# A change to a kernel

A Trainium2 kernel in raw Bass for eight cores. Each change is traced through the code before it is run; then its result is given, and at the end why.

## The inputs

From the reference program:

~~~python
D_MODEL = 2048
BATCH = 4
SEQ = 2048
DEPTH = 1
MEM_LEN = 256
HEAD_DIM = 128
NSA_HEADS = 8
NSA_KV_HEADS = 2
NSA_GROUP = NSA_HEADS // NSA_KV_HEADS
NSA_WIDTH = NSA_HEADS * HEAD_DIM
KV_WIDTH = NSA_KV_HEADS * HEAD_DIM
N_BRANCH = 3
CONV_WIDTH = D_MODEL - NSA_WIDTH
CONV_KERNEL = 31
CMP_LEN = 32
CMP_STRIDE = 16
SEL_BLK = 64
N_SEL = 16
WINDOW = 512
Q_BLOCK = 128
SEL_Q_CHUNK = 64
MEM_HEADS = 4
MEM_WIDTH = MEM_HEADS * HEAD_DIM
FFN_HIDDEN = -(-8 * D_MODEL // (3 * 256)) * 256
IN_SIZES = (NSA_WIDTH, KV_WIDTH, KV_WIDTH, KV_WIDTH, KV_WIDTH, KV_WIDTH, KV_WIDTH, N_BRANCH * NSA_HEADS, 2 * CONV_WIDTH)
IN_WIDTH = sum(IN_SIZES)
NEG_INF = -1e30
FORCE_BONUS = 1e3
kernel_name = 'hymba_nsa_conformer_hybrid_block'
def setup_inputs(seed: int = 0) -> dict:
    key = jax.random.key(seed)
    ks = jax.random.split(key, 40)
    f32 = jnp.float32
    def nrm(k, shape, scale):
        return jax.random.normal(k, shape, f32) * scale
    def gain(k, n):
        return 1.0 + 0.01 * jax.random.normal(k, (DEPTH, n), f32)
    L, dh = DEPTH, HEAD_DIM
    return {
        'x': nrm(ks[0], (BATCH, SEQ, D_MODEL), 1.0),
        'mem': nrm(ks[1], (BATCH, MEM_LEN, D_MODEL), 1.0),
        'norm_mix': gain(ks[2], D_MODEL),
        'w_in': nrm(ks[3], (L, D_MODEL, IN_WIDTH), D_MODEL ** -0.5),
        'gate_b': nrm(ks[4], (L, N_BRANCH * NSA_HEADS), 0.01),
        'q_norm': gain(ks[5], dh),
        'k_norm_cmp': gain(ks[6], dh),
        'k_norm_slc': gain(ks[7], dh),
        'k_norm_win': gain(ks[8], dh),
        'cmp_pos_k': nrm(ks[9], (L, CMP_LEN, dh), 0.1),
        'cmp_pos_v': nrm(ks[10], (L, CMP_LEN, dh), 0.1),
        'cmp_k_w1': nrm(ks[11], (L, CMP_LEN * dh, dh), (CMP_LEN * dh) ** -0.5),
        'cmp_k_w2': nrm(ks[12], (L, dh, dh), dh ** -0.5),
        'cmp_v_w1': nrm(ks[13], (L, CMP_LEN * dh, dh), (CMP_LEN * dh) ** -0.5),
        'cmp_v_w2': nrm(ks[14], (L, dh, dh), dh ** -0.5),
        'conv_w': nrm(ks[15], (L, CONV_KERNEL, CONV_WIDTH), CONV_KERNEL ** -0.5),
        'conv_b': nrm(ks[16], (L, CONV_WIDTH), 0.01),
        'conv_ln_g': gain(ks[17], CONV_WIDTH),
        'conv_ln_b': nrm(ks[18], (L, CONV_WIDTH), 0.01),
        'w_out': nrm(ks[19], (L, NSA_WIDTH + CONV_WIDTH, D_MODEL), (NSA_WIDTH + CONV_WIDTH) ** -0.5),
        'norm_mem_q': gain(ks[20], D_MODEL),
        'norm_mem_kv': gain(ks[21], D_MODEL),
        'w_mq': nrm(ks[22], (L, D_MODEL, MEM_WIDTH), D_MODEL ** -0.5),
        'w_mk': nrm(ks[23], (L, D_MODEL, MEM_WIDTH), D_MODEL ** -0.5),
        'w_mv': nrm(ks[24], (L, D_MODEL, MEM_WIDTH), D_MODEL ** -0.5),
        'mq_norm': gain(ks[25], dh),
        'mk_norm': gain(ks[26], dh),
        'w_mo': nrm(ks[27], (L, MEM_WIDTH, D_MODEL), MEM_WIDTH ** -0.5),
        'norm_ffn': gain(ks[28], D_MODEL),
        'w_gate': nrm(ks[29], (L, D_MODEL, FFN_HIDDEN), D_MODEL ** -0.5),
        'w_up': nrm(ks[30], (L, D_MODEL, FFN_HIDDEN), D_MODEL ** -0.5),
        'w_down': nrm(ks[31], (L, FFN_HIDDEN, D_MODEL), FFN_HIDDEN ** -0.5),
    }
~~~

## The kernel

This version passes the check below. Parts that the changes do not touch are left out, as marked.

~~~python
import numpy as np
import ml_dtypes
from contextlib import ExitStack
import concourse.bass as bass
import concourse.mybir as mybir
from concourse.bass_utils import run_bass_kernel_spmd
F32 = mybir.dt.float32
BF16 = mybir.dt.bfloat16
AF = mybir.ActivationFunctionType
ALU = mybir.AluOpType
NPBF = ml_dtypes.bfloat16
D = 2048
TQ = 1024
# ... lines 14 to 18 left out
BIG = 32768.0
NV = 129
NVC = 161
C_Q, C_KC, C_VC, C_KSL, C_VSL, C_KW, C_VW, C_G, C_U = 0, 1024, 1280, 1536, 1792, 2048, 2304, 2560, 2584
PV_NMIX, PV_NMQ, PV_NMKV, PV_NFFN = 0, 16, 32, 48
PV_QN, PV_KNC, PV_KNS, PV_KNW, PV_MQN, PV_MKN = 64, 65, 66, 67, 68, 69
# ... lines 25 to 28 left out
NPV = PV_POSV + 32
CB_CS, CB_WS, CB_TRI, CB_CM, CB_OV, CB_ID, CB_ONE = 0, 128, 256, 384, 1408, 1441, 1569
NCB = 1697
CHUNK = [256] + [512] * 7
NCH = [TQ // c for c in CHUNK]
BOFF = [16 * sum(NCH[:h]) for h in range(NH)]
BCMP = 16 * sum(NCH)
COFF = [BCMP + sum(NCH[:h]) for h in range(NH)]
# ... lines 37 to 50 stand in the diff
    n = 0
    def __init__(self, h):
        self.h = h
        Sem.n += 1
        self.id = Sem.n
class Tok:
# ... lines 57 to 76 left out
        for _, c in list(i.outs[0].ap)[1:]:
# ... lines 78 to 138 left out
class Scope:
    def __init__(self, K):
        self.K = K
        self.blocks = []
        self.bufs = []
    def close(self):
        toks = {}
        for b in self.bufs:
            for t in list(b.w.values()) + list(b.r.values()):
                _add(toks, t)
        for off, n in self.blocks:
            self.K.arena_release(off, n)
            self.K.history.append((off, off + n, toks))
        self.blocks, self.bufs = [], []
# ... lines 153 to 162 left out
class Kern:
# ... lines 164 to 171 left out
    def new_sem(self, name):
        self.nsem += 1
        return Sem(self.nc.alloc_semaphore(name=f"s{self.nsem}_{name}"))
    def buf(self, name):
        b = Buf(name, self.fence)
        if self.cur_scope is not None:
            self.cur_scope.bufs.append(b)
        self.fence_used = True
        return b
# ... lines 181 to 195 left out
    def scope(self):
        return Scope(self)
    def tile(self, S, name, shape, dt, hi=False):
        esz = 4 if dt == F32 else 2
        nel = int(np.prod(shape[1:]))
        nb = (nel * esz + 63) // 64 * 64
        for i, (o, l) in (reversed(list(enumerate(self.afree))) if hi else enumerate(self.afree)):
            if l >= nb:
                self.afree[i] = (o, l - nb) if hi else (o + nb, l - nb)
                if l == nb:
                    self.afree.pop(i)
                if hi:
                    o = o + l - nb
                break
        else:
            raise RuntimeError(f"arena OOM allocating {name} {shape} ({nb}B); free={self.afree}")
        S.blocks.append((o, nb))
        if self.fence_used:
            self.fence, self.fence_used = {}, False
        self.cur_scope = S
        for a, b, toks in self.history:
            if a < o + nb and o < b:
                for t in toks.values():
                    _add(self.fence, t)
        self.apeak = max(self.apeak, o + nb)
        v = self.arena[:, o // 2:o // 2 + nel * esz // 2]
        if dt == F32:
            v = v.bitcast(F32)
        if len(shape) == 3:
            v = v.rearrange("p (a b) -> p a b", a=shape[1])
        elif len(shape) == 4:
            v = v.rearrange("p (a b c) -> p a b c", a=shape[1], b=shape[2])
        return v
# ... lines 229 to 256 left out
    def op(self, E, fn, r=(), w=(), pw=()):
        self._waits(E, r, w, pw)
        ins = fn()
        tok = E.issue(ins)
        self._upd(tok, r, w, pw)
        return tok
    def dma(self, Q, out, in_, r=(), w=(), pw=(), owner=None, joins=False, **kw):
        if owner is None:
            owner = (list(w) + list(pw) + list(r))[0]
        if joins:
            self._waits(Q, r, (), ())
        else:
            self._waits(Q, r, w, pw)
        if owner.dsem is None:
            owner.dsem = self.new_sem("d" + owner.name)
        ins = Q.eng.dma_start(out=out, in_=in_, **kw)
        owner.dcnt += 16
        ins.then_inc(owner.dsem.h, 16)
        Q.clk = max(Q.clk, Q.at)
        Q.at = 0.0
        tok = Tok(owner.dsem, owner.dcnt, None, Q.clk + 3000.0)
        self._upd(tok, r, w, pw)
        return tok
    def mark(self, name):
        self.marks.append((name, self.PE.nins, self.ACT.nins, self.DVE.nins))
    def build(self):
        nc = self.nc
        es = self.es
        dr = lambda n, s, dt=F32: nc.dram_tensor(n, list(s), dt, kind="ExternalInput").ap()
        self.xc = dr("xc", [TC, D])
        self.memb = dr("memb", [256, D])
        self.w_g = dr("w_g", [D, 24])
        self.wblk_d = dr("wblk", [NBLK, 128, 4096])
# ... lines 290 to 296 stand in the diff
        self.bonus_d = dr("bonus", [128, 256])
        self.y = nc.dram_tensor("y", [TQ, D], F32, kind="ExternalOutput").ap()
        self.outtoks = []
        self.marks = []
        self.PE = Eng(self, nc.tensor, "pe", is_pe=True)
        self.ACT = Eng(self, nc.scalar, "act")
        self.DVE = Eng(self, nc.vector, "dve")
        self.POOL = Eng(self, nc.gpsimd, "pool")
        self.SP = Eng(self, nc.sync, "sp")
        PE, ACT, DVE, POOL, SP = self.PE, self.ACT, self.DVE, self.POOL, self.SP
        op, dma = self.op, self.dma
        self.arena_init()
        self.bank = []
        self.bankb = []
        self.pair = {}
        for i in range(8):
# ... lines 313 to 316 left out
            else:
                self.bank.append(es.enter_context(nc.psum_tensor(f"bank{i}", [128, 512], F32)))
            self.bankb.append(self.buf(f"bank{i}"))
            self.bankb[-1].excl = True
        bank, bankb = self.bank, self.bankb
        G = self.scope()
        pvec = self.tile(G, "pvec", [128, NPV], F32)
        pvb = self.buf("pvec")
        cid = self.tile(G, "cid", [128, 256], BF16)
        cidb = self.buf("cid")
# ... lines 327 to 330 left out
        MK = self.scope()
        kmnT = self.tile(MK, "kmnT", [128, 4, 256], BF16, hi=True)
        kmnTb = [self.buf(f"kmnT{h}") for h in range(4)]
        vmaug = self.tile(MK, "vmaug", [128, 2, 4, NV], BF16, hi=True)
        vmaugb = self.buf("vmaug")
        NX = 4
        S0 = self.scope()
# ... lines 338 to 344 stand in the diff
        xtok += [xload(1)]
        dma(SP, pvec[:, :], self.pvec_d, w=[pvb])
        xtok += [xload(gt) for gt in range(2, NX)]
        op(DVE, lambda: nc.vector.memset(eps[:, 0:1], 1e-6), w=[epsb])
        op(DVE, lambda: nc.vector.memset(eps[:, 1:2], 1e-5), pw=[epsb])
# ... lines 350 to 352 left out
        ones = cid[:, 128:256]
# ... lines 354 to 356 left out
        self.wq = []
# ... lines 358 to 360 left out
        def wissue(limit=None, behind=None):
            POOL.wait(behind)
# ... lines 363 to 373 left out
        self.wcur = 0
        self.wheld = []
        def wget():
            i = self.wcur
            self.wcur += 1
            wissue()
            assert i < self.wnext_issue, "weight block not issuable: too many blocks held"
            self.wheld.append(i)
            s_ = i % NSLOT
            shp = self.wq[i][1]
            return wslot[s_][:, :].rearrange("p (k n) -> p k n", k=shp[0]), wslotb[s_]
        def wrel(n=None, newest=False):
            n = len(self.wheld) if n is None else n
            for _ in range(n):
                self.wreleased.add(self.wheld.pop(-1 if newest else 0))
            wissue()
        def wready(i):
            return i < self.wnext_issue
        def wtake(i):
            wissue()
            assert wready(i)
            self.wheld.append(i)
            s_ = i % NSLOT
            shp = self.wq[i][1]
            return wslot[s_][:, :].rearrange("p (k n) -> p k n", k=shp[0]), wslotb[s_]
        def wdone(i):
            self.wheld.remove(i)
            self.wreleased.add(i)
# ... lines 402 to 408 stand in the diff
        w2 = self.tile(G, "w2", [128, 2, 128], BF16)
        w2b = self.buf("w2")
        wissue(1, xtok[1])
        wissue(4, xtok[2])
        rot_proj = Rot([0, 1, 2, 3])
# ... lines 414 to 416 left out
        def evac_engine():
            self.flip ^= 1
            return ACT if self.flip else DVE
        def copy_op(E, out, in_, r, w=(), pw=()):
            if E is ACT:
                return op(ACT, lambda: nc.scalar.copy(out=out, in_=in_), r=r, w=w, pw=pw)
            return op(E, lambda: E.eng.tensor_copy(out=out, in_=in_), r=r, w=w, pw=pw)
        def norm_tile_a(xap, xbufs, xs_, xsb_, ss_, ssb_):
            op(ACT, lambda: nc.scalar.activation(out=xs_[:, :], in_=xap, func=AF.Square, accum_out=ss_[:, 0:1]), r=xbufs, w=[xsb_, ssb_])
            op(ACT, lambda: nc.scalar.activation(out=ss_[:, 1:2], in_=ss_[:, 0:1], func=AF.Ln, scale=1.0 / D, bias=eps[:, 0:1]), r=[epsb], w=[ssb_])
            op(ACT, lambda: nc.scalar.activation(out=ss_[:, 2:3], in_=ss_[:, 1:2], func=AF.Exp, scale=-0.5), w=[ssb_])
            op(DVE, lambda: nc.vector.tensor_scalar(out=xs_[:, :], in0=xap, scalar1=ss_[:, 2:3], scalar2=None, op0=ALU.mult), r=list(xbufs) + [ssb_], w=[xsb_])
        def norm_tile_b(gcol, dstT, t0, dstbuf, xs_, xsb_, tail=None):
            for half in range(2):
                bi = rot_tr.next()
                bv = bank[bi][:, :].bitcast(BF16)
                for c8 in range(8):
                    c = half * 8 + c8
                    op(PE, lambda: nc.tensor.transpose(out=bv[:, c8 * 128:(c8 + 1) * 128], in_=xs_[:, c * 128:(c + 1) * 128], identity=ident), r=[xsb_, cidb], w=[bankb[bi]])
                src = bv[:, 0:1024].rearrange("p (c t) -> p c t", c=8)
                dst = dstT[:, half * 8:(half + 1) * 8, t0:t0 + 128]
                g = pvec[:, gcol + half * 8:gcol + half * 8 + 8].unsqueeze(2).broadcast_to([128, 8, 128])
                op(DVE, lambda: nc.vector.tensor_tensor(out=dst, in0=src, in1=g, op=ALU.mult), r=[bankb[bi], pvb], pw=[dstbuf])
                if tail is not None:
                    op(POOL, lambda: nc.gpsimd.tensor_copy(out=dstT[:, half * 8:(half + 1) * 8, 0:32], in_=dstT[:, half * 8:(half + 1) * 8, t0 + 96:t0 + 128]), r=[dstbuf], pw=[tail])
# ... lines 442 to 447 left out
        def pnorm(psi, n, gain_ap, gain_bufs, dst, dstb):
            j = rot_sq.next()
            ps = bank[psi]
            op(ACT, lambda: nc.scalar.activation(out=sqt[j][:, 0:n], in_=ps[:, 0:n], func=AF.Square), r=[bankb[psi]], w=[sqtb[j]])
            def tail():
                si = rot_ssq.next()
                op(PE, lambda: nc.tensor.matmul(bank[si][:, 0:n], lhsT=ones, rhs=sqt[j][:, 0:n], start=True, stop=True), r=[sqtb[j], cidb], w=[bankb[si]])
                op(ACT, lambda: nc.scalar.activation(out=rtt[j][:, 0:n], in_=bank[si][:, 0:n], func=AF.Ln, scale=1.0 / DH, bias=eps[:, 0:1]), r=[bankb[si], epsb], w=[rttb[j]])
                op(ACT, lambda: nc.scalar.activation(out=rtt[j][:, 0:n], in_=rtt[j][:, 0:n], func=AF.Exp, scale=-0.5), w=[rttb[j]])
                op(DVE, lambda: nc.vector.scalar_tensor_tensor(out=dst, in0=ps[:, 0:n], scalar=gain_ap, in1=rtt[j][:, 0:n], op0=ALU.mult, op1=ALU.mult), r=[bankb[psi], rttb[j]] + list(gain_bufs), pw=[dstb])
            self.deferred.append(tail)
# ... lines 459 to 462 left out
        def proj_fm(wt, wb, cc, actT, actbufs, t0, n):
            psi = rot_proj.next()
            for kc in range(16):
                op(PE, lambda: nc.tensor.matmul(bank[psi][:, 0:n], lhsT=wt[:, kc, cc * 128:(cc + 1) * 128], rhs=actT[:, kc, t0:t0 + n], start=(kc == 0), stop=(kc == 15)), r=[wb] + list(actbufs), w=[bankb[psi]])
            flush(0)
            return psi
        def proj_tm(wt, wb, actT, actbufs, t0, ncols, kcs=16):
            psi = rot_proj.next()
            for kc in range(kcs):
                op(PE, lambda: nc.tensor.matmul(bank[psi][:, 0:ncols], lhsT=actT[:, kc, t0:t0 + 128], rhs=wt[:, kc, 0:ncols], start=(kc == 0), stop=(kc == kcs - 1)), r=[wb] + list(actbufs), w=[bankb[psi]])
            flush(0)
            return psi
        A = self.scope()
        cbf = self.tile(A, "cbf", [128, CB_ID], BF16)
        cbb = self.buf("cbf")
        dma(SP, cbf[:, :], self.cbf_d[:, 0:CB_ID], w=[cbb])
        KnS = self.tile(A, "KnS", [128, 2, TC], BF16)
        KnW = self.tile(A, "KnW", [128, 2, TC - 512], BF16)
        KnTb = [[self.buf(f"KnT{i}_{c}") for c in range(4)] for i in range(4)]
# ... lines 482 to 484 left out
        CK = self.scope()
        kcvcT = self.tile(CK, "kcvcT", [128, 4, 16, 128], BF16)
        kcvcb = [self.buf(f"kcvc{i}") for i in range(4)]
        op(POOL, lambda: nc.gpsimd.memset(VaugS[:, :, :, 128:129], 1.0), w=Vaugb)
        op(POOL, lambda: nc.gpsimd.memset(VaugW[:, :, :, 128:129], 1.0), w=Vaugb)
        op(POOL, lambda: nc.gpsimd.memset(vmaug[:, :, :, 128:129], 1.0), w=[vmaugb])
        hT = self.tile(P1, "hT", [128, 16, 1056], BF16)
        hTb = [self.buf(f"hT{c}") for c in range(2)]
# ... lines 493 to 500 stand in the diff
        def norm_a(gt):
            xj = gt % NX
            norm_tile_a(xt[xj][:, :], [xtb[xj]], xs0[gt % 3], xs0b[gt % 3], ss0[xj], ss0b[xj])
            if gt < 2:
                SP.wait(list(wslotb[gt + 1].w.values())[0])
            if gt + NX < 18:
                xtok.append(xload(gt + NX))
# ... lines 508 to 517 stand in the diff
            t0_, hb_ = 32 + (q_ % 2) * 512, hTb[q_ % 2]
            if k_ == len(kvw):
                kvw.append(wget())
            wt, wb = kvw[k_]
            tg = q_ * 512
            if kind in ("kc", "vc", "ksl", "kw"):
                for cc in range(2):
                    psi = proj_fm(wt, wb, cc, hT, [hb_], t0_, 512)
                    if kind in ("kc", "vc"):
                        idx = (0 if kind == "kc" else 2) + cc
                        copy_op(evac_engine(), kcvcT[:, idx, :, q_ * 32:(q_ + 1) * 32], bank[psi][:, :].rearrange("p (c r) -> p r c", r=16), r=[bankb[psi]], pw=[kcvcb[idx]])
                    else:
                        idx = (0 if kind == "ksl" else 2) + cc
                        gcol = PV_KNS if kind == "ksl" else PV_KNW
                        pnorm(psi, 512, pvec[:, gcol:gcol + 1], [pvb], (KnS[:, cc, tg:tg + 512] if kind == "ksl" else KnW[:, cc, tg - 512:tg]), KnTb[idx][q_])
                    mid(2 * cc + 1)
            else:
                for tt in range(4):
                    psi = proj_tm(wt, wb, hT, [hb_], t0_ + tt * 128, 256)
                    kt = q_ * 4 + tt
                    E = evac_engine()
                    src = bank[psi][:, 0:256].rearrange("p (g d) -> p g d", g=2)
                    copy_op(E, (VaugS[:, kt, :, 0:128] if kind == "vsl" else VaugW[:, kt - 4, :, 0:128]), src, r=[bankb[psi]], pw=[Vaugb[kt]])
                    mid(tt)
            if q_ == 3:
                wrel(1)
        self.mark("p1_start")
        def late_loads():
            dma(POOL, wg[:, :, :], self.w_g.rearrange("(k p) n -> p k n", p=128), w=[wgb])
            dma(POOL, w2[:, 0, :], self.w2k, w=[w2b])
            dma(POOL, w2[:, 1, :], self.w2v, pw=[w2b])
        norm_a(0)
        norm_a(1)
        norm_b(0)
        op(DVE, lambda: nc.vector.tensor_scalar(out=eps[:, 2:3], in0=pvec[:, PV_QN:PV_QN + 1], scalar1=DH ** -0.5, scalar2=None, op0=ALU.mult), r=[pvb], pw=[epsb])
        op(DVE, lambda: nc.vector.tensor_scalar(out=eps[:, 3:4], in0=pvec[:, PV_MQN:PV_MQN + 1], scalar1=DH ** -0.5, scalar2=None, op0=ALU.mult), r=[pvb], pw=[epsb])
        norm_a(2)
        norm_b(1)
        norm_a(3)
# ... lines 557 to 568 stand in the diff
        for q_ in range(4):
# ... lines 570 to 576 stand in the diff
        S0.close()
        CT = self.scope()
        qnT = self.tile(CT, "qnT", [128, NH, TQ], BF16)
        qnTb = [[self.buf(f"qnT{h}_{c}") for c in range(2)] for h in range(NH)]
        gates = self.tile(A, "gates", [128, 8, 24], F32)
        gatesb = self.buf("gates")
        HG = self.scope()
# ... lines 584 to 595 left out
        op(DVE, lambda: nc.vector.tensor_copy(out=posbf[:, :], in_=pvec[:, PV_POSK:PV_POSK + 64]), r=[pvb], w=[posbfb])
        self.mark("q_proj")
        def gate_tile(tt):
# ... lines 599 to 601 left out
            op(DVE, lambda: nc.vector.tensor_tensor(out=gates[:, tt, :], in0=bank[psi][:, 0:24], in1=pvec[:, PV_GB:PV_GB + 24], op=ALU.add), r=[bankb[psi], pvb], pw=[gatesb])
        for blk in range(4):
            wt, wb = wget()
            for cc in range(2):
                h = blk * 2 + cc
                for tc in range(2):
                    psi = proj_fm(wt, wb, cc, hT, [hTb[tc]], 32 + tc * 512, 512)
                    pnorm(psi, 512, eps[:, 2:3], [epsb], qnT[:, h, tc * 512:(tc + 1) * 512], qnTb[h][tc])
                    if tc == 0:
                        gate_tile(h)
            if blk == 3:
                op(ACT, lambda: nc.scalar.activation(out=gates[:, :, :], in_=gates[:, :, :], func=AF.Exp, scale=-1.0), w=[gatesb])
# ... lines 614 to 634 stand in the diff
        rot_sg = Rot([0, 1])
        hseg = [[htailb, hTb[0]], hTb, [hTb[1]]]
        def ready(bufs):
            return max([0.0] + [_seen(t, PE) for b in bufs for t in b.w.values()])
        def vacant(bufs):
# ... lines 640 to 645 stand in the diff
                wbt, wbb = wget()
                for cc in range(2):
                    ch = j4 * 2 + cc
                    for seg in range(3):
                        c0 = 352 * seg
                        for kc in range(16):
                            op(PE, lambda: nc.tensor.matmul(bank[6][:, 0:352], lhsT=wbt[:, kc, cc * 128:(cc + 1) * 128], rhs=hT[:, kc, c0:c0 + 352], start=(kc == 0), stop=(kc == 15)), r=[wbb] + hseg[seg], w=[bankb[6]])
                            yield True
                        j = rot_sg.next()
                        op(ACT, lambda: nc.scalar.activation(out=sg[j][:, 0:352], in_=bank[6][:, 0:352], func=AF.Tanh, scale=0.5), r=[bankb[6]], w=[sgb[j]])
                        for kc in range(16):
                            op(PE, lambda: nc.tensor.matmul(bank[7][:, 0:352], lhsT=wa[:, kc, cc * 128:(cc + 1) * 128], rhs=hT[:, kc, c0:c0 + 352], start=(kc == 0), stop=(kc == 15)), r=[wab] + hseg[seg], w=[bankb[7]])
                            yield True
                        op(DVE, lambda: nc.vector.scalar_tensor_tensor(out=hglu[:, ch, c0:c0 + 352], in0=sg[j][:, 0:352], scalar=1.0, in1=bank[7][:, 0:352], op0=ALU.add, op1=ALU.mult), r=[bankb[7], sgb[j]], pw=[hglub[ch]])
                wrel()
                if j4 == 1:
# ... lines 662 to 671 stand in the diff
                j = len(h4_free) + len(h4_at)
                t_ = self.tile(HG, f"h4_{j}", [128, 4, 544], BF16)
                h4_free.append((t_, self.buf(f"h4_{j}")))
        def h4_more(limit):
            while h4_free and h4_next[0] < limit:
                k = h4_next[0]
                h4_next[0] += 1
                tc, half, qd = k // 8, (k % 8) // 4, k % 4
                t_, b_ = h4_at[k] = h4_free.pop(0)
                for i in range(4):
                    c0 = tc * 512 + 1 + i
                    tok = dma(SP, t_[32 * i:32 * i + 32, :, 0:540], hglu[32 * qd:32 * qd + 32, 4 * half:4 * half + 4, c0:c0 + 540], r=hglub[4 * half:4 * half + 4], w=[b_] if i == 0 else [], pw=[] if i == 0 else [b_], owner=b_, joins=i > 0)
                    for c in range(4 * half, 4 * half + 4):
                        _add(catTb[8 + c][tc].r, tok)
        catB = hglu
        self.cur_scope = CT
        catTb = list(qnTb) + [[self.buf(f"catT{c}_{t}") for t in range(2)] for c in range(8, 16)]
        def settle(ready_=(), vac=()):
# ... lines 690 to 747 stand in the diff
            yield from settle([rsb, meanb])
            for ch in range(8):
                op(DVE, lambda: nc.vector.tensor_tensor(out=cv[:, ch, :], in0=cv[:, ch, :], in1=mean, op=ALU.subtract), r=[meanb], w=[cvb_[ch]])
                op(DVE, lambda: nc.vector.tensor_tensor(out=cv[:, ch, :], in0=cv[:, ch, :], in1=rs, op=ALU.mult), r=[rsb], w=[cvb_[ch]])
                yield from settle([cvb_[ch]])
                op(ACT, lambda: nc.scalar.activation(out=catB[:, ch, tc * 512:(tc + 1) * 512], in_=cv[:, ch, :], func=AF.Silu, scale=pvec[:, PV_LNG + ch:PV_LNG + ch + 1], bias=pvec[:, PV_LNB + ch:PV_LNB + ch + 1]), r=[cvb_[ch], pvb], w=[catTb[8 + ch][tc]])
        C1 = self.scope()
# ... lines 755 to 762 left out
        w1s = [wget(), wget()]
        fill = u_proj()
# ... lines 765 to 768 left out
        for kind in range(2):
            w1, w1b = w1s[kind]
# ... lines 771 to 777 left out
            for l in range(32):
                src = kcvcT[:, 2 * kind:2 * kind + 2, l % 16, l // 16:l // 16 + 127]
# ... lines 780 to 802 left out
        AT = self.scope()
# ... lines 804 to 863 left out
        def finish(Ob, nv, h, n, br, mode):
# ... lines 865 to 877 left out
            for j in range(4):
                ob = Ob[j // 2]
                o0 = (j % 2) * nv
                src = bank[ob][:, o0:o0 + 128]
                f = rd[:, 4 + j:5 + j]
                acc = ocomb[:, j, hl, :]
# ... lines 884 to 897 left out
        def topk(n):
# ... lines 899 to 908 left out
            def spread():
# ... lines 910 to 916 left out
                for c in range(nt // 4):
                    bs = Emdb if c == nt // 4 - 1 else [Emb[c]]
                    for hf in range(2):
                        src = self.sel_d[n].rearrange("(i two) q -> two i q", two=2)[hf, 4 * c:4 * c + 4, :].unsqueeze(0).broadcast_to([64, 4, 512])
                        dma(SP, Em[64 * hf:64 * hf + 64, 4 * c:4 * c + 4, :], src, r=[seldb[n]], w=bs if hf == 0 else [], pw=bs if hf else [], owner=bs[0], joins=hf > 0)
                for m in range(4):
                    blk = Em[:, nt - 4 + m, m * 128:(m + 1) * 128]
# ... lines 924 to 989 left out
        def run_stream(jobs, L, filler):
# ... lines 991 to 997 left out
            while nxt or pend or later:
# ... lines 999 to 1006 left out
                t, kind, k = min(cands, key=lambda c: (max(c[0], PE.clk), c[1]))
# ... lines 1008 to 1045 left out
        def norm_half(N, gcol, dst, dstb, by_act=False, gate=None):
            x3, xbufs, n, xs, xsb, ss, ssb = N
            def stat(i):
                s_, sb_ = ss[i % 2], ssb[i % 2]
# ... lines 1050 to 1057 left out
            for i in range(n):
# ... lines 1059 to 1066 left out
                for half in range(2):
# ... lines 1068 to 1070 left out
                    for c8 in range(8):
                        c = half * 8 + c8
                        op(PE, lambda: nc.tensor.transpose(out=bv[:, c8 * 128:(c8 + 1) * 128], in_=xs[i % 2][:, c * 128:(c + 1) * 128], identity=ident), r=[xsb[i % 2], cidb], w=[bankb[bi]])
                    src = bv[:, 0:1024].rearrange("p (c t) -> p c t", c=8)
                    g = pvec[:, gcol + half * 8:gcol + half * 8 + 8].unsqueeze(2).broadcast_to([128, 8, 128])
                    op(DVE, lambda: nc.vector.tensor_tensor(out=dst[:, half * 8:(half + 1) * 8, i * 128:(i + 1) * 128], in0=src, in1=g, op=ALU.mult), r=[bankb[bi], pvb], w=[dstb] if i == 0 and half == 0 else [], pw=[] if i == 0 and half == 0 else [dstb])
        self.mark("conv")
        xr, xrb, XS = [None, None], [None, None], [self.scope(), self.scope()]
        def xr_tile(h):
            xr[h] = self.tile(XS[h], f"xres{h}", [128, 4, D], F32)
            xrb[h] = [[self.buf(f"xres{h}_{t}_{c}") for c in range(8)] for t in range(4)]
        def xr_load(h):
            for tt in range(4):
# ... lines 1084 to 1091 stand in the diff
                    PE.clk = t
        def both(main, side):
            for t in main:
# ... lines 1095 to 1105 stand in the diff
        rot_f = Rot([0, 1])
        rot_m = Rot([2, 3])
        def w_out_block(cb, wt, wb, h, rot):
            for tt in range(4):
                psi = rot.next()
                for kc in range(16):
                    cat_ = catA if kc < 8 else catB
                    op(PE, lambda: nc.tensor.matmul(bank[psi][:, 0:256], lhsT=cat_[:, kc % 8, h * 512 + tt * 128:h * 512 + (tt + 1) * 128], rhs=wt[:, kc, 0:256], start=(kc == 0), stop=(kc == 15)), r=[wb, catTb[kc][h]], w=[bankb[psi]])
                    yield True
                dst = xr[h][:, tt, cb * 256:(cb + 1) * 256]
                op(DVE, lambda: nc.vector.tensor_tensor(out=dst, in0=bank[psi][:, 0:256], in1=dst, op=ALU.add), r=[bankb[psi]], w=[xrb[h][tt][cb]])
        wo = {}
        for cb in range(8):
            wt, wb = wget()
            wo[cb] = (self.wcur - 1, wt, wb)
            both(w_out_block(cb, wt, wb, 0, rot_proj), fill)
            if cb < 2:
# ... lines 1123 to 1127 left out
        def w_out_second():
            for cb in (2, 3, 4, 5, 6, 7, 1, 0):
# ... lines 1130 to 1132 left out
                i, wt, wb = wo[cb]
# ... lines 1134 to 1154 left out
        def mq(h, hb, hbb):
            for blk in range(2):
# ... lines 1157 to 1159 left out
                wt, wb = wtake(i)
# ... lines 1161 to 1173 left out
        def mattn(h):
# ... lines 1175 to 1180 left out
            def pop():
                hd, mt, pj = pend_.pop(0)
# ... lines 1183 to 1224 left out
        def mo(h):
# ... lines 1226 to 1230 left out
            for tt in range(4):
                for cb4 in range(4):
                    psi = rot_f4.next()
                    for kc in range(4):
                        _, wt, wb = wmo[kc // 2]
# ... lines 1236 to 1258 left out
        def glu(aj, wgt, wgb_, wut, wub, cc, tc, pg, pu):
            hb, hbb = h3[tc]
# ... lines 1261 to 1375 left out
        def down(pairs, last=False):
            for tt in range(8):
# ... lines 1378 to 1387 left out
                if last:
                    ob_ = self.buf(f"out{tt}")
                    dma(SP, self.y[tt * 128:(tt + 1) * 128, :], xr[h][:, tt % 4, :], r=xrb[h][tt % 4], owner=ob_)
                    self.outtoks.append((ob_.dsem, ob_.dcnt))
            for d_ in pairs:
                wdone(d_[3])
        def wtaken():
            wt, wb = wget()
            return wt, wb, self.wcur - 1
        act_sums()
        for jb in range(2):
            ia, (wgt, wgb_), ib, (wut, wub) = wgu[jb]
            for cc in range(2):
                drain(glu(jb, wgt, wgb_, wut, wub, cc, 1, rot_g.next(), rot_u.next()))
# ... lines 1402 to 1411 left out
        for jb in range(2, 22):
            aj = jb % 2
            for gate in (True, False):
                wt, wb, i = cur
# ... lines 1416 to 1435 left out
def _consts(s):
# ... lines 1437 to 1439 left out
    cs = np.where(qq < kk, -BIG, 0.0)
# ... lines 1441 to 1443 left out
    cc = np.arange(128)[:, None]
# ... lines 1445 to 1451 left out
    ones = np.ones((128, 128), np.float32)
    cbf = np.concatenate([cs, ws, tri, cm, ovaug, ident, ones], axis=1)
    assert cbf.shape[1] == NCB
    bias = np.zeros((128, NBIAS), np.float32)
# ... lines 1456 to 1465 left out
    blk = np.arange(32)[None, :]
# ... lines 1467 to 1473 left out
def _pvec(I):
    pv = np.zeros((128, NPV), np.float32)
    f = lambda a: np.asarray(a, np.float32)
    pv[:, PV_NMIX:PV_NMIX + 16] = f(I["norm_mix"])[0].reshape(16, 128).T
    pv[:, PV_NMQ:PV_NMQ + 16] = f(I["norm_mem_q"])[0].reshape(16, 128).T
    pv[:, PV_NMKV:PV_NMKV + 16] = f(I["norm_mem_kv"])[0].reshape(16, 128).T
    pv[:, PV_NFFN:PV_NFFN + 16] = f(I["norm_ffn"])[0].reshape(16, 128).T
    pv[:, PV_QN] = f(I["q_norm"])[0]
    pv[:, PV_KNC] = f(I["k_norm_cmp"])[0]
    pv[:, PV_KNS] = f(I["k_norm_slc"])[0]
    pv[:, PV_KNW] = f(I["k_norm_win"])[0]
    pv[:, PV_MQN] = f(I["mq_norm"])[0]
    pv[:, PV_MKN] = f(I["mk_norm"])[0]
    pv[:, PV_CB:PV_CB + 8] = f(I["conv_b"])[0][CPERM].reshape(8, 128).T
    pv[:, PV_LNG:PV_LNG + 8] = f(I["conv_ln_g"])[0][CPERM].reshape(8, 128).T
    pv[:, PV_LNB:PV_LNB + 8] = f(I["conv_ln_b"])[0][CPERM].reshape(8, 128).T
    pv[:, PV_GB:PV_GB + 24] = f(I["gate_b"])[0][None, :]
    pv[:, PV_POSK:PV_POSK + 32] = f(I["cmp_pos_k"])[0].T
    pv[:, PV_POSV:PV_POSV + 32] = f(I["cmp_pos_v"])[0].T
    return pv
def _conv_blocks(I):
# ... lines 1495 to 1511 stand in the diff
            b = f("cmp_k_w1" if n == "w1k" else "cmp_v_w1").reshape(32, 128, 128)
        else:
            kind, i = (n[:-1], int(n[-1])) if n[0] == "q" else (n[:2], int(n[2:]))
            if kind == "q":
                b = cols(w_in, C_Q + 256 * i)
            elif kind in ("ua", "ub"):
                b = cols(w_in, C_U + 256 * i + (1024 if kind == "ub" else 0))
            elif kind in ("mo", "dn"):
                b = rows(f({"mo": "w_mo", "dn": "w_down"}[kind]), 256 * i)
            elif kind == "wo":
                b = cols(w_out, 256 * i)
            else:
                b = cols(f({"mk": "w_mk", "mv": "w_mv", "mq": "w_mq", "gt": "w_gate", "up": "w_up"}[kind]), 256 * i)
        out[k] = b.transpose(1, 0, 2).reshape(128, 4096)
    return out
def make_in_maps(I):
    f = lambda a: np.ascontiguousarray(np.asarray(a, np.float32))
    x = f(I["x"])
    mem = f(I["mem"])
    w_in = f(I["w_in"])[0]
# ... lines 1532 to 1538 stand in the diff
    for core in range(8):
        b, s = core // 2, core % 2
        if s == 1:
            xc = x[b]
        else:
            xc = np.concatenate([np.zeros((TQ, D), np.float32), x[b, :TQ]], axis=0)
        m = dict(shared)
        m["xc"] = np.ascontiguousarray(xc)
        m["memb"] = mem[b]
        m["cbf"], m["biasT"], m["bonus"] = cs[s]
        maps.append(m)
# ... lines 1550 to 1564 left out
~~~

## The check

Each version is built for the chip and then run in the instruction-level simulator with its race detector on. The run must end, and the outputs must be finite and agree with the reference within bounds. A version can fail by a data race, a semaphore race, a deadlock, NaN or inf, wrong values, a read of memory that it has not written, or a refusal by the build. The simulator fills memory that was never written with NaN and refuses most reads of bytes that still belong to an earlier tile. The race detector takes semaphore waits and drains, with what follows from them, as order. Queue order serves between TensorE's matmuls and transposes, except in the row-tile case below; on another engine it does not order a compute instruction's write after an earlier compute instruction's read, whatever the distance. It also counts as data races, when nothing orders them, two engines on one PSUM bank and 32-partition quadrant, reads included; two matmuls from different row tiles of one tiling mode into one bank and quadrant; and two Pool instructions in which different Q7 cores both read or both write the same 16 partitions, the cores being counted from each operand's start partition. A wait on an engine's compute instruction covers its earlier compute instructions. Most reads of SBUF or PSUM bytes last written under another tensor's name are refused, padding included.

## Change 1, to the kernel above

~~~diff
--- before.py
+++ after.py
@@ -37,14 +37,15 @@
 NBIAS = BCMP + sum(NCH)
 NPTS = 7
 KV_COLS = {"kc": C_KC, "vc": C_VC, "ksl": C_KSL, "vsl": C_VSL, "kw": C_KW, "vw": C_VW}
-BLOCK_ORDER = list(KV_COLS) + [f"q{i}" for i in range(4)] + ["mk0", "mk1", "mv0", "mv1", "w1k", "w1v"]
+BLOCK_ORDER = list(KV_COLS) + [f"q{i}" for i in range(4)] + ["w1k", "w1v"]
 for _i in range(4):
     BLOCK_ORDER += [f"ua{_i}", f"ub{_i}"]
-BLOCK_ORDER += [f"wo{i}" for i in range(8)] + ["mq0", "mq1", "wo1", "wo0", "mq0", "mq1", "mo0", "mo1"]
+BLOCK_ORDER += ["cg0", "cg1"] + [f"wo{i}" for i in range(8)] + ["mq0", "mq1", "wo1", "wo0", "mq0", "mq1", "mo0", "mo1"]
 BLOCK_ORDER += ["gt0"]
 for _i in range(0, 22, 2):
     BLOCK_ORDER += [f"up{_i}", f"gt{_i + 1}", f"up{_i + 1}"] + [f"gt{_i + 2}"] * (_i < 20) + [f"dn{_i}", f"dn{_i + 1}"]
-BLOCKS = list(dict.fromkeys(BLOCK_ORDER))
+MEM_BLOCKS = ["mk0", "mk1", "mv0", "mv1"]
+BLOCKS = list(dict.fromkeys(BLOCK_ORDER + MEM_BLOCKS))
 BLOCK_AT = {n: i for i, n in enumerate(BLOCKS)}
 NBLK = len(BLOCKS)
 class Sem:
@@ -290,7 +291,6 @@
         self.w2k = dr("w2k", [128, 128])
         self.w2v = dr("w2v", [128, 128])
         self.pvec_d = dr("pvec", [128, NPV])
-        self.cdiag_d = dr("cdiag", [8, 128, 1024])
         self.cbf_d = dr("cbf", [128, NCB], BF16)
         self.bias_d = dr("biasT", [128, NBIAS])
         self.sel_d = [nc.dram_tensor(f"sel{i}", [32, 512], BF16, kind="Internal").ap() for i in range(4)]
@@ -338,7 +338,8 @@
         xt = [self.tile(S0, f"xt{j}", [128, D], F32, hi=True) for j in range(NX)]
         xtb = [self.buf(f"xt{j}") for j in range(NX)]
         def xload(gt):
-            src = self.xc[gt * 128:(gt + 1) * 128, :] if gt < 16 else self.memb[(gt - 16) * 128:(gt - 15) * 128, :]
+            i = gt - 2 if gt > 9 else gt
+            src = self.memb[(gt - 8) * 128:(gt - 7) * 128, :] if gt in (8, 9) else self.xc[i * 128:(i + 1) * 128, :]
             return dma(SP, xt[gt % NX][:, :], src, w=[xtb[gt % NX]])
         xtok = [xload(0)]
         dma(SP, cid[:, :], self.cbf_d[:, CB_ID:CB_ID + 256], w=[cidb])
@@ -402,7 +403,7 @@
             wissue()
         kvblocks = ["kc", "vc", "ksl", "vsl", "kw", "vw"]
         for name in BLOCK_ORDER:
-            self.wq.append((BLOCK_AT[name], (32, 128) if name[:2] == "w1" else (2, 2048) if name[:2] in ("mo", "dn") else (16, 256)))
+            self.wq.append((BLOCK_AT[name], (32, 128) if name[:2] == "w1" else (2, 2048) if name[:2] in ("mo", "dn") else (128, 32) if name[:2] == "cg" else (16, 256)))
         self.wo_at = BLOCK_ORDER.index("wo0")
         wg = self.tile(G, "wg", [128, 16, 24], BF16)
         wgb = self.buf("wg")
@@ -493,8 +494,7 @@
         htailb = self.buf("htail")
         xs0 = [self.tile(S0, f"xs{j}", [128, D], BF16) for j in range(3)]
         xs0b = [self.buf(f"xs{j}") for j in range(3)]
-        HM = self.scope()
-        hmT = self.tile(HM, "hmT", [128, 16, 256], BF16)
+        hmT = self.tile(S0, "hmT", [128, 16, 256], BF16)
         hmTb = self.buf("hmT")
         ss0 = [self.tile(S0, f"ss{j}", [128, 4], F32) for j in range(NX)]
         ss0b = [self.buf(f"ss{j}") for j in range(NX)]
@@ -508,10 +508,10 @@
             if gt == 3:
                 wissue(6, xtok[7])
         def norm_b(gt):
-            q_, i_ = gt // 4, gt % 4
-            if gt >= 16:
-                norm_tile_b(PV_NMKV, hmT, 128 * i_, hmTb, xs0[gt % 3], xs0b[gt % 3])
+            if gt in (8, 9):
+                norm_tile_b(PV_NMKV, hmT, 128 * (gt - 8), hmTb, xs0[gt % 3], xs0b[gt % 3])
                 return
+            q_, i_ = (gt - 2 * (gt > 9)) // 4, (gt - 2 * (gt > 9)) % 4
             norm_tile_b(PV_NMIX, hT, 32 + (q_ % 2) * 512 + i_ * 128, hTb[q_ % 2], xs0[gt % 3], xs0b[gt % 3], tail=htailb if gt == 7 else None)
         kvw = []
         def kv_block(q_, kind, k_, mid):
@@ -557,12 +557,29 @@
         norm_b(2)
         norm_b(3)
         early = {("vc", 3): [(norm_a, 4)], ("ksl", 1): [(norm_b, 4), (norm_a, 5)], ("ksl", 3): [(norm_b, 5), (norm_a, 6)], ("vsl", 2): [(norm_b, 6), (norm_a, 7)], ("vsl", 3): [(norm_b, 7), (norm_a, 8)]}
+        wmk = self.tile(S0, "wmk", [128, 16, 256], BF16)
+        wmkb = self.buf("wmk")
+        def mem_load(j):
+            dma(POOL, wmk[:, :, :], self.wblk_d[BLOCK_AT[MEM_BLOCKS[j]], :, :].rearrange("p (k n) -> p k n", k=16), w=[wmkb])
+        def mem_block(j):
+            for half in range(2):
+                if j < 2:
+                    h = j * 2 + half
+                    psi = proj_fm(wmk, wmkb, half, hmT, [hmTb], 0, 256)
+                    pnorm(psi, 256, pvec[:, PV_MKN:PV_MKN + 1], [pvb], kmnT[:, h, :], kmnTb[h])
+                else:
+                    psi = proj_tm(wmk, wmkb, hmT, [hmTb], half * 128, 256)
+                    src = bank[psi][:, 0:256].rearrange("p (g d) -> p g d", g=2)
+                    copy_op(evac_engine(), vmaug[:, half, j * 2 - 4:j * 2 - 2, 0:128], src, r=[bankb[psi]], pw=[vmaugb])
+            if j < 3:
+                mem_load(j + 1)
+        mem_at = {(1, 3): 0, (1, 5): 1, (2, 1): 2, (2, 3): 3}
         def next_norm(q_, k_, step):
-            gt = (q_ + 1) * 4 + k_
+            gt = 8 + k_ if q_ == 1 else 14 + k_
             if q_ == 0:
                 for fn, t in early.get((kvblocks[k_], step), []):
                     fn(t)
-            elif step == 1 and k_ < (4 if q_ < 3 else 2):
+            elif step == 1 and k_ < (0, 6, 4, 0)[q_]:
                 norm_b(gt)
                 if gt + 1 < 18:
                     norm_a(gt + 1)
@@ -570,7 +587,10 @@
             for k_, kind in enumerate(kvblocks):
                 if q_ > 0 or kind not in ("kw", "vw"):
                     kv_block(q_, kind, k_, lambda step: next_norm(q_, k_, step))
+                if (q_, k_) in mem_at:
+                    mem_block(mem_at[q_, k_])
             if q_ == 0:
+                mem_load(0)
                 wissue(len(self.wq))
             if q_ == 1:
                 late_loads()
@@ -614,21 +634,6 @@
                 op(DVE, lambda: nc.vector.tensor_scalar(out=gates[:, :, :], in0=gates[:, :, :], scalar1=1.0, scalar2=None, op0=ALU.add), w=[gatesb])
                 op(DVE, lambda: nc.vector.reciprocal(out=gates[:, :, :], in_=gates[:, :, :]), w=[gatesb])
             wrel()
-        for blk in range(2):
-            wt, wb = wget()
-            for cc in range(2):
-                h = blk * 2 + cc
-                psi = proj_fm(wt, wb, cc, hmT, [hmTb], 0, 256)
-                pnorm(psi, 256, pvec[:, PV_MKN:PV_MKN + 1], [pvb], kmnT[:, h, :], kmnTb[h])
-            wrel()
-        for blk in range(2):
-            wt, wb = wget()
-            for mt in range(2):
-                psi = proj_tm(wt, wb, hmT, [hmTb], mt * 128, 256)
-                src = bank[psi][:, 0:256].rearrange("p (g d) -> p g d", g=2)
-                copy_op(evac_engine(), vmaug[:, mt, blk * 2:blk * 2 + 2, 0:128], src, r=[bankb[psi]], pw=[vmaugb])
-            wrel()
-        HM.close()
         self.mark("compress")
         sg = rtt
         sgb = rttb
@@ -640,6 +645,7 @@
             return max([0.0] + [_seen(t, PE) for b in bufs for t in list(b.w.values()) + list(b.r.values())])
         def need(ready_=(), vac=()):
             return max(ready(ready_), vacant(vac))
+        cg = []
         def u_proj():
             for j4 in range(4):
                 wa, wab = wget()
@@ -662,10 +668,13 @@
                     h4_tiles(1)
                     h4_more(1)
             P1.close()
-            conv_tiles(0, 2)
+            for _ in range(2):
+                cg.append(wget() + (self.wcur - 1,))
+            conv_tiles(0)
             h4_tiles(3)
             h4_more(8)
             yield from conv_half(0)
+            yield from conv_norm(0, (6, 7))
         h4_free, h4_at, h4_next = [], {}, [0]
         def h4_tiles(n):
             for _ in range(n):
@@ -690,58 +699,65 @@
             while need(ready_, vac) > PE.clk:
                 yield need(ready_, vac)
         CONV = [{}, {}]
-        def conv_tiles(tc, ndg):
+        def conv_tiles(tc):
             X = CONV[tc]
             X["acc"] = self.tile(HG, f"acc{tc}", [128, 2, 512], F32, hi=True)
             X["accb"] = [self.buf(f"acc{tc}_{c}") for c in range(2)]
             X["cv"] = self.tile(HG, f"cv{tc}", [128, 8, 512], F32, hi=tc == 1)
             X["cvb"] = [self.buf(f"cv{tc}_{c}") for c in range(8)]
-            X["dg"], X["dgb"] = [], []
-            for j in range(ndg):
-                X["dg"].append(self.tile(HG, f"dg{tc}_{j}", [128, 32, 32], BF16))
-                X["dgb"].append(self.buf(f"dg{tc}_{j}"))
-            for ch in range(ndg):
-                dg_load(X, ch)
-        def dg_load(X, ch):
-            j = ch % len(X["dg"])
-            dma(POOL, X["dg"][j][:, :, :], self.cdiag_d[ch, :, :].rearrange("p (s n) -> p s n", s=32), w=[X["dgb"][j]])
+            if tc:
+                X["cs"] = [self.tile(HG, f"cs{j}", [128, 2, 512], BF16, hi=True) for j in range(2)]
+                X["csb"] = [[self.buf(f"cs{j}_{k}") for k in range(2)] for j in range(2)]
         def conv_half(tc):
             X = CONV[tc]
-            cv, cvb_, dg, dgb, acc, accb = [X[n] for n in ("cv", "cvb", "dg", "dgb", "acc", "accb")]
+            cv, cvb_, acc, accb = [X[n] for n in ("cv", "cvb", "acc", "accb")]
+            def stats(ch, j):
+                for kind in range(2):
+                    op(PE, lambda: nc.tensor.matmul(bank[4 + kind][:, :], lhsT=ones, rhs=X["cs"][j][:, kind, :], start=(ch == 0), stop=(ch == 7)), r=[X["csb"][j][kind], cidb], w=[bankb[4 + kind]])
             for ch in range(8):
                 k = tc * 8 + ch
-                h4_more(8 * tc + 8)
-                b, j, dj = 6 + k % 2, k % 2, ch % len(dg)
+                h4_more(16)
+                b, j = 6 + k % 2, k % 2
+                dg, dgb, _ = cg[ch // 4]
                 hj, hb = h4_at[k]
-                yield from settle([dgb[dj], hb], [bankb[b]])
+                yield from settle([dgb, hb], [bankb[b]])
                 for st in range(8):
                     for g in range(4):
-                        op(PE, lambda: nc.tensor.matmul(bank[b][32 * g:32 * g + 32, :], lhsT=dg[dj][:, 8 * g + st, :], rhs=hj[:, g, 4 * st:4 * st + 512], start=(st == 0), stop=(st == 7), skip_group_check=True), r=[dgb[dj], hb], w=[bankb[b]])
+                        op(PE, lambda: nc.tensor.matmul(bank[b][32 * g:32 * g + 32, :], lhsT=dg[:, 32 * (ch % 4) + 8 * g + st, :], rhs=hj[:, g, 4 * st:4 * st + 512], start=(st == 0), stop=(st == 7), skip_group_check=True), r=[dgb, hb], w=[bankb[b]])
                         yield True
                 h4_free.append(h4_at.pop(k))
-                h4_more(16 if AT.blocks == [] else 8)
-                if ch + len(dg) < 8:
-                    dg_load(X, ch + len(dg))
+                h4_more(16)
+                if tc and ch:
+                    stats(ch - 1, 1 - j)
                 cb = pvec[:, PV_CB + ch:PV_CB + ch + 1]
                 op(ACT, lambda: nc.scalar.activation(out=cv[:, ch, :], in_=bank[b][:, :], func=AF.Identity, bias=cb, scale=0.5), r=[bankb[b], pvb], w=[cvb_[ch]])
+                if tc:
+                    op(ACT, lambda: nc.scalar.activation(out=X["cs"][j][:, 1, :], in_=bank[b][:, :], func=AF.Square, bias=cb, scale=0.5), r=[bankb[b], pvb], w=[X["csb"][j][1]])
+                    op(DVE, lambda: nc.vector.tensor_copy(out=X["cs"][j][:, 0, :], in_=cv[:, ch, :]), r=[cvb_[ch]], w=[X["csb"][j][0]])
+                    continue
                 sq, sqb = (acc[:, 1, :], accb[1]) if ch == 0 else (rtt[j][:, :], rttb[j])
                 op(ACT, lambda: nc.scalar.activation(out=sq, in_=bank[b][:, :], func=AF.Square, bias=cb, scale=0.5), r=[bankb[b], pvb], w=[sqb])
                 if ch:
                     a0, a0b = (cv[:, 0, :], [cvb_[0]]) if ch == 1 else (acc[:, 0, :], [])
                     op(POOL, lambda: nc.gpsimd.tensor_tensor(out=acc[:, 0, :], in0=a0, in1=cv[:, ch, :], op=ALU.add), r=a0b + [cvb_[ch]], w=[accb[0]])
                     op(POOL, lambda: nc.gpsimd.tensor_tensor(out=acc[:, 1, :], in0=acc[:, 1, :], in1=sq, op=ALU.add), r=[sqb], w=[accb[1]])
+            if tc:
+                stats(7, 1)
         def conv_norm(tc, sb_):
             X = CONV[tc]
             cv, cvb_, acc, accb = [X[n] for n in ("cv", "cvb", "acc", "accb")]
             mean, meanb, rs, rsb = acc[:, 0, :], accb[0], acc[:, 1, :], accb[1]
             for kind in range(2):
+                if tc:
+                    break
                 yield from settle([accb[kind]], [bankb[sb_[kind]]])
                 op(PE, lambda: nc.tensor.matmul(bank[sb_[kind]][:, :], lhsT=ones32[:, :], rhs=acc[:, kind, :], start=True, stop=True), r=[accb[kind], ones32b], w=[bankb[sb_[kind]]])
                 yield True
-            op(ACT, lambda: nc.scalar.activation(out=rs, in_=bank[sb_[0]][:, :], func=AF.Square), r=[bankb[sb_[0]]], w=[rsb])
-            op(ACT, lambda: nc.scalar.copy(out=mean, in_=bank[sb_[0]][:, :]), r=[bankb[sb_[0]]], w=[meanb])
+            f = 1.0 / 1024 if tc else 1.0
+            op(ACT, lambda: nc.scalar.activation(out=rs, in_=bank[sb_[0]][:, :], func=AF.Square, scale=f), r=[bankb[sb_[0]]], w=[rsb])
+            op(ACT, lambda: nc.scalar.activation(out=mean, in_=bank[sb_[0]][:, :], func=AF.Copy, scale=f), r=[bankb[sb_[0]]], w=[meanb])
             yield from settle([rsb, bankb[sb_[1]]])
-            op(DVE, lambda: nc.vector.tensor_tensor(out=rs, in0=bank[sb_[1]][:, :], in1=rs, op=ALU.subtract), r=[bankb[sb_[1]]], w=[rsb])
+            op(DVE, lambda: nc.vector.scalar_tensor_tensor(out=rs, in0=bank[sb_[1]][:, :], scalar=f, in1=rs, op0=ALU.mult, op1=ALU.subtract), r=[bankb[sb_[1]]], w=[rsb])
             yield from settle([rsb])
             op(ACT, lambda: nc.scalar.activation(out=rs, in_=rs, func=AF.Ln, bias=eps[:, 1:2]), r=[epsb], w=[rsb])
             op(ACT, lambda: nc.scalar.activation(out=rs, in_=rs, func=AF.Exp, scale=-0.5), w=[rsb])
@@ -1084,8 +1100,9 @@
                 r0 = TQ + h * 512 + tt * 128
                 dma(SP, xr[h][:, tt, :], self.xc[r0:r0 + 128, :], w=xrb[h][tt], owner=xrb[h][tt][0])
         xr_tile(0)
-        conv_tiles(1, 7)
-        h4_tiles(1)
+        h4_tiles(4)
+        h4_more(16)
+        conv_tiles(1)
         def rest(gen):
             for t in gen:
                 if t is not True:
@@ -1095,11 +1112,12 @@
                 if t is not True:
                     PE.clk = t
                 next(side, None)
-        rest(fill)
+        side = fill
         xr_load(0)
-        side = conv_norm(0, (4, 5))
         both(conv_half(1), side)
         rest(side)
+        for _, _, i in cg:
+            wdone(i)
         self.mark("w_out")
         fill = conv_norm(1, (4, 5))
         rot_proj = Rot([0, 1, 2, 3])
@@ -1495,17 +1513,21 @@
     cw = np.asarray(I["conv_w"], np.float32)[0][:, CPERM]
     taps = np.concatenate([np.zeros((1, 1024), np.float32), cw], axis=0)
     taps = taps.reshape(8, 4, 32, 32).transpose(1, 3, 2, 0).reshape(128, 8, 32)
-    out = np.zeros((8, 128, 32, 32), np.float32)
+    out = np.zeros((128, 8, 32, 32), np.float32)
     for p in range(128):
-        out[:, p, :, p % 32] = taps[p]
-    return out.reshape(8, 128, 1024)
+        out[p, :, :, p % 32] = taps[p]
+    return out.reshape(128, 2, 4096)
 def _pack_blocks(I):
     f = lambda n: np.asarray(I[n], np.float32)[0]
     w_in, w_out = f("w_in"), f("w_out")[np.concatenate([np.arange(1024), 1024 + CPERM])]
     cols = lambda w, c: w[:, c:c + 256].reshape(16, 128, 256)
     rows = lambda w, r: w[r:r + 256].reshape(2, 128, 2048)
     out = np.empty((NBLK, 128, 4096), np.float32)
+    taps = _conv_blocks(I)
     for n, k in BLOCK_AT.items():
+        if n[:2] == "cg":
+            out[k] = taps[:, int(n[2:])]
+            continue
         if n in KV_COLS:
             b = cols(w_in, KV_COLS[n])
         elif n[:2] == "w1":
@@ -1532,7 +1554,7 @@
     shared = {
         "w_g": np.ascontiguousarray(w_in[:, C_G:C_G + 24]), "wblk": _pack_blocks(I),
         "w2k": f(I["cmp_k_w2"])[0], "w2v": f(I["cmp_v_w2"])[0],
-        "pvec": _pvec(I), "cdiag": _conv_blocks(I),
+        "pvec": _pvec(I),
     }
     cs = [_consts(0), _consts(1)]
     maps = []
~~~

### Trace

1. The hunks, in order.
- `BLOCK_ORDER`: mk/mv leave the ring, `cg0`, `cg1` enter before `wo0`; `MEM_BLOCKS` are appended to `BLOCKS`.
- `cdiag_d` is removed.
- `xload`: tiles 8 and 9 are memory rows; later tiles shift by 2.
- `wq`: cg blocks get shape (128, 32).
- `hmT` moves to scope `S0`.
- `norm_b`: the same remapping.
- New `wmk`, `mem_load`, `mem_block`, `mem_at`; `next_norm` is re-indexed.
- The kv loop calls `mem_block` and `mem_load(0)`.
- The old mk/mv projections are removed.
- `u_proj`: takes two cg blocks and appends `conv_norm(0, (6, 7))`.
- `conv_tiles`, `conv_half`, `conv_norm`: new `cs` tiles, statistics in banks 4 and 5, `h4_more(16)`, scale `f`.
- `h4_tiles(4)`, `h4_more(16)`, `conv_tiles(1)`; `side = fill`; `wdone` of the cg blocks.
- Host packing of cg.

2. Normalisation schedule. With q_=0, `early` ends at `norm_b(7)`, `norm_a(8)`. With q_=1, gt = 8+k_ for k_ < 6, so `norm_b` covers 8..13 and `norm_a` 9..14. With q_=2, gt = 14+k_ for k_ < 4, so `norm_b` covers 14..17.
`mid` fires with step 1 once per block, for both the cc loop (1, 3) and the tt loop (0..3).
gt 10..13 map to x tiles 8..11, q_=2, `hTb[0]`, written while q_=1 reads `hTb[1]`. gt 14..17 map to tiles 12..15, `hTb[1]`, written during q_=2.
`tail` at gt == 7 is still x tile 7. `xload` gives the same map: gt=8 reads `memb[0:128]`, gt=17 reads `xc` tile 15. The indices agree.

3. Memory projections. `hmT` is complete after (1,1), and its first read is `mem_block(0)` at (1,3) with `r=[wb] + [hmTb]`.
`mem_load(j+1)` has `w=[wmkb]` and follows the matmuls that list `wmkb` as read, so the reload waits on them. It is issued from POOL, which the Trainium skill (DMA: Bandwidth & Descriptors) names as the queue that may cast fp32 to bf16.
For j=2 the `vmaug` slice is heads 0:2; for j=3 it is 2:4.
The deferred `pnorm` tail of `mem_block(1)` half 1 is flushed by `flush(0)` in the first projection of (2,0), one rotation step later. Its bank is therefore not yet reused.
`S0.close()` comes after (2,3) and records the tokens of `hmTb` and `wmkb`. `buf` registers into `cur_scope`, which the preceding `tile(S0, ...)` sets.

4. Packing. `taps` is [128, 8, 32], and `out[p, :, :, p % 32]` has shape [8, 32], which matches `taps[p]`. After `reshape(128, 2, 4096)`, block i holds ch 4i..4i+3, each 32×32.
`wget` views the block with k=128 as [128, 128, 32]. Index `32*(ch%4)+8*g+st` peaks at 96+24+7 = 127, inside the view.
Order of `wget`: w1k, w1v, ua/ub ×4, cg0, cg1, wo0, as in `BLOCK_ORDER`. This holds because `cg.append` runs inside `fill` before the wo loop. The tuple takes `self.wcur - 1` after `wget()` has incremented it.
`NSLOT` is left out, so holding two slots cannot be counted.

5. `h4` supply. Four tiles exist during `conv_half(0)`. k=0..3 load first, and each freed tile loads the next k; the limit of 16 lets k=8..11 load after ch 4..7. `h4_tiles(4)` then loads 12..15.
Names use j = 4..7, all new.
The DMA for tc=1 reads `hglu` columns 513+i..1052+i, at most 1056, the width that three segments of 352 fill.

6. Can the Silu of half 0 overwrite `hglu` before the tc=1 loads read it? Since `catB = hglu`, `conv_norm(0)` writes columns 0:512 of channel ch. The tc=1 loads start at column `512 + 1 + i` = 513, so the bytes are disjoint.
The tc=0 loads read columns 1..543, and their tokens go into `catTb[8 + c][0].r`, on which the Silu's `w=` waits.
The Silu for tc=1 writes 512:1024 and waits on the tc=1 tokens. The tc=0 loads of columns 512..543 finished before the matmuls that precede it.

7. Banks 6 and 7 with two generators. `conv_norm(0, (6, 7))` now sits at the end of `fill`, and `rest(fill)` is removed. `both(conv_half(1), side)` advances `side` one step per yield of the main generator, and `conv_half(1)` accumulates in bank 6 (k=8), then bank 7 (k=9).
The question is how far `fill` has advanced when the attention stream ends.
- If it is past the DVE read of `bank[sb_[1]]`, the remainder touches no PSUM.
- If it is inside `conv_half(0)` or before those reads, two groups interleave in one bank. A `start=True` matmul of the side would clear the bits of the main group. The Trainium skill (PSUM — Partial Sum Buffer) states that this gives wrong sums and no error.

The old `h4_more(16 if AT.blocks == [] else 8)` allowed for `conv_half(0)` running on after `AT` closed, which hints that the tail of `fill` can outlast attention. In that case `h4_at[8]` might also be unloaded: with `h4_next` at 4..7, the four new tiles take lower k and the lookup raises.
How many steps `run_stream` takes from the filler is left out, so the position cannot be fixed.

8. Statistics for tc=1. `stats(ch-1, 1-j)` reads the `cs` pair written in the previous trip, where j = k%2 = ch%2. The final `stats(7, 1)` matches j=1.
The rewrite of `cs[j]` at ch waits through `w=` on the read by `stats(ch-2, j)`, issued in trip ch-1.
`start=(ch == 0)` opens each of banks 4 and 5, with one group per bank, 512 fp32 columns, and bf16 operands on both sides. `conv_norm(0)` no longer uses these banks.
The bank-b readers are both ACT; the DVE copy reads `cv` in SBUF with `r=[cvb_[ch]]`.

9. Scale. `ones` holds 1.0, so banks 4 and 5 hold sums over 1024 channels. `Square` with scale f gives mean², `Copy` with an immediate scale gives the mean, and `bank5*f - rs` gives the variance.
For tc=0, f=1, which reproduces the old subtraction.
The `scalar_tensor_tensor` has one PSUM tensor input. bf16 rounding of the addends averages out over 1024 channels.
For tc=1, `acc` is first written by these two activations and only then read.

10. Space per partition.
- During `S0`: `wmk` adds 16×256×2 = 8192 B.
- At the second conv half: three more `h4` tiles add 3×4352 = 13056 B and `cs` adds 4096 B, while nine `dg` tiles, 18432 B, are gone. The net is −1280 B.
- The freed `hmT` block now returns earlier, which changes fragmentation.

The arena size is left out, so the total cannot be formed.

11. Weighing. No fault is certain from the printed lines; indices, scales and the new waits close.
The open risk is step 7, where an unfinished `fill` would give wrong values in banks 6 and 7 or a refusal at build. The arena and slot counts come second.
The riskiest access that can be traced is the reload of `wmk` over a block that TensorE reads, closed by `w=[wmkb]` in `mem_load`.
The forecast is a pass, with moderate confidence.

Verdict before the run: it passes the check (chance of passing: 62 in 100).

### Result

The version produced NaN or inf.

~~~text
NonfiniteError: dt.float32@arena_set+51440:[[52992, 128], [1, 512]]_acted has 16862 nan elements, 25.7293701171875%
~~~

## Trying a fix

Step 7: 51440 fp32 (205760 bytes), one 512-column row, is likely `acc0[:, 1, :]`, `rs` in `conv_norm(0, (6, 7))`. `conv_half(1)` adds into bank 6 before `Square` reads it, so the mean square exceeds bank 7 and `Ln` gives 16862 NaNs. Separate banks keep the overlap.

~~~diff
--- before.py
+++ after.py
@@ -718,5 +718,5 @@
                 k = tc * 8 + ch
                 h4_more(16)
-                b, j = 6 + k % 2, k % 2
+                b, j = (0 if tc else 6) + k % 2, k % 2
                 dg, dgb, _ = cg[ch // 4]
                 hj, hb = h4_at[k]
~~~

`conv_half(1)` now accumulates in banks 0 and 1 and sums in 4 and 5, while the unfinished `fill` keeps 6 and 7, so no group is cut into. `bankb[b]` orders the new banks against attention before and `w_out_block` after. No space or slot count changes. The risks are a left-out user of banks 0 and 1 during `both`, or a later fault that the NaN hid; a pass is likely. Chance of passing: 83 in 100.

The patched version passed the check.

The pass bears out the shared banks. It does not by itself show that row 51440 was `rs`. If the message's row length of 52992 fp32 is the arena, the row starts 6208 bytes below its end: 2048 for `kmnT`, 2112 for `vmaug` and 2048 for the second row of `acc0`. That fits `rs`, as long as no left-out `hi=True` tile comes between. "the mean square exceeds bank 7" should say the square of the mean; the run does not show which bank was corrupted. The patch cures the fault and leaves the two generators interleaved; that nothing else needed banks 0 and 1 there was a guess at left-out lines. The patched version was not run on a chip.

## Why change 1 failed

The Trainium skill (PSUM — Partial Sum Buffer) gives the rule: a matmul with `start=True` overwrites, and a later one adds where the bits are set, whichever group the data belongs to. `w=[bankb[b]]` orders the accesses as emitted, so no race is reported.

The earlier kernel was protected by `rest(fill)` and by `conv_norm(0, (4, 5))`. The interleaving is fixed at build, so a chip would get the same corrupted statistics (not run).

The trace in hindsight. Step 7 found the shared banks and left them open: "the position cannot be fixed". Step 11 then forecast a pass all the same. The removed lines showed that `fill` could be unfinished (`rest(fill)`) and that `conv_norm(0, (4, 5))` only began after it. Appending that norm lengthened `fill`, so an unfinished tail was the case to assume.

Step 7 also followed only one direction, "A `start=True` matmul of the side would clear the bits of the main group". It did not follow a `conv_half(1)` matmul landing between a statistics matmul and its read, across `yield True`. From there the subtraction leads to `Ln`, so step 11's "wrong values" should have allowed for NaN.

Step 5 assumed `conv_half(0)` had finished. The `h4_at[8]` lookup feared in step 7 did not raise, and the patched version keeps those lines. Step 7's range "`h4_next` at 4..7" was also too wide: four new tiles take four consecutive k, so from 5 on they reach k=8, and only `h4_next` at 4 would leave it unloaded.

To carry over. When a change interleaves two generators, list the PSUM banks and 32-partition quadrants each holds across a `yield` and treat a shared one as a fault unless it can be shown that neither generator writes where the other has still to read, nor issues a `start=True` matmul while the other's group there is open, for example because one is drained first. Follow the corrupted values in both directions to their consumers, since wrong sums can make a variance negative, and `Ln` then gives NaN.
